# A change to a kernel

A Trainium2 kernel in raw Bass. Each change is traced through the code before it is run; then its result is given, and at the end why.

## The inputs

From the reference program:

~~~python
D_MODEL = 1024
BATCH = 1
SEQ = 256
DEPTH = 2
DEC_BATCH = 8
DEC_SEQ = 16
PAST_LEN = 128
CHUNK = 64
Q_BLOCK = 128
EPS = 1e-6
N_MOD = 6
POOL_GROUPS = 4
POOL_GDIM = 64
POOL_WIDTH = POOL_GROUPS * POOL_GDIM
POOL_WINDOWS = (2, 4, 8, 16)
POOL_HIST = max(POOL_WINDOWS) - 1
GMLP_GROUPS = 4
GMLP_GDIM = 64
GMLP_WIDTH = GMLP_GROUPS * GMLP_GDIM
GMLP_CHUNK = 128
ATT_HEADS = 4
ATT_QK_DIM = 64
ATT_V_DIM = 128
ATT_QK_WIDTH = ATT_HEADS * 2 * ATT_QK_DIM
ATT_WIDTH = ATT_HEADS * ATT_V_DIM
MIX_WIDTH = POOL_WIDTH + GMLP_WIDTH + ATT_WIDTH
IN_WIDTH = POOL_WIDTH + 2 * GMLP_WIDTH + 2 * ATT_QK_WIDTH + ATT_WIDTH
SPLIT_POINTS = (POOL_WIDTH, POOL_WIDTH + GMLP_WIDTH, POOL_WIDTH + 2 * GMLP_WIDTH,
                POOL_WIDTH + 2 * GMLP_WIDTH + ATT_QK_WIDTH,
                POOL_WIDTH + 2 * GMLP_WIDTH + 2 * ATT_QK_WIDTH)
REL_BUCKETS = 32
REL_MAX_DIST = 128
PEER_HEADS = 8
PEER_NKEYS = 128
PEER_EXPERTS = PEER_NKEYS * PEER_NKEYS
PEER_HALF = 128
PEER_TOPK = 16
def setup_inputs(seed: int = 0) -> dict:
    key = jax.random.key(seed)
    ks = jax.random.split(key, 32)
    f32 = jnp.float32
    D = D_MODEL
    def nrm(k, shape, s):
        return jax.random.normal(k, shape, f32) * s
    return {
        'x_prompt': nrm(ks[0], (BATCH, SEQ, D), 1.0),
        'x_sample': nrm(ks[1], (DEC_BATCH, DEC_SEQ, D), 1.0),
        'c_prompt': nrm(ks[2], (BATCH, D), 1.0),
        'c_sample': nrm(ks[3], (DEC_BATCH, D), 1.0),
        'cache_k': nrm(ks[4], (DEPTH, DEC_BATCH, PAST_LEN, ATT_HEADS, 2 * ATT_QK_DIM), 1.0),
        'cache_v': nrm(ks[5], (DEPTH, DEC_BATCH, PAST_LEN, ATT_HEADS, ATT_V_DIM), 1.0),
        'state_pool': nrm(ks[6], (DEPTH, DEC_BATCH, POOL_HIST, POOL_WIDTH), 1.0),
        'rel_bias': nrm(ks[7], (REL_BUCKETS, ATT_HEADS), 0.2),
        'w_ada': nrm(ks[8], (DEPTH, D, N_MOD * D), 0.5 * D ** -0.5),
        'b_ada': nrm(ks[9], (DEPTH, N_MOD * D), 0.02),
        'g_norm': 1.0 + nrm(ks[10], (DEPTH, 2, D), 0.05),
        'w_in': nrm(ks[11], (DEPTH, D, IN_WIDTH), D ** -0.5),
        'w_out': nrm(ks[12], (DEPTH, MIX_WIDTH, D), MIX_WIDTH ** -0.5),
        'w_pool': nrm(ks[13], (DEPTH, POOL_GROUPS, POOL_GDIM, POOL_GDIM), POOL_GDIM ** -0.5),
        's_pool': 1.0 + nrm(ks[14], (DEPTH, POOL_WIDTH), 0.1),
        'g_gv': 1.0 + nrm(ks[15], (DEPTH, GMLP_WIDTH), 0.05),
        'w_s': nrm(ks[16], (DEPTH, GMLP_GROUPS, GMLP_CHUNK, GMLP_CHUNK), GMLP_CHUNK ** -0.5),
        'b_s': 1.0 + nrm(ks[17], (DEPTH, GMLP_GROUPS, GMLP_CHUNK), 0.1),
        'g_qk': 1.0 + nrm(ks[18], (DEPTH, 2, ATT_QK_DIM), 0.05),
        'lam_vecs': nrm(ks[19], (DEPTH, 4, ATT_QK_DIM), 0.1),
        'g_sub': 1.0 + nrm(ks[20], (DEPTH, ATT_WIDTH), 0.05),
        'w_pq': nrm(ks[21], (DEPTH, D, PEER_HEADS * PEER_QDIM), D ** -0.5),
        'sub_keys': nrm(ks[22], (DEPTH, PEER_HEADS, 2, PEER_NKEYS, PEER_HALF), PEER_HALF ** -0.5),
        'u_tab': nrm(ks[23], (DEPTH, PEER_EXPERTS, D), D ** -0.5),
        'v_tab': nrm(ks[24], (DEPTH, PEER_EXPERTS, D), PEER_HEADS ** -0.5),
    }
def setup_inputs(seed=0):
    import zlib
    import numpy as np
    out = dict(_drawn_inputs(seed))
    spreads = {}
    factors = {'s_pool': 2.756, 'lam_vecs': 5.106, 'g_sub': 4.292, 'b_s': 3.014}
    for name, (base, spread) in spreads.items():
        noise = np.random.default_rng([zlib.crc32(name.encode()), seed]).standard_normal(out[name].shape)
        drawn = base * np.exp(spread * noise) if base else spread * noise
        out[name] = __import__('jax').numpy.asarray(drawn.astype(out[name].dtype))
    for name, factor in factors.items():
        out[name] = (out[name] * factor).astype(out[name].dtype)
    return out
~~~

## The kernel

This version passes the check below. Parts that the changes do not touch are left out, as marked.

~~~python
import math
from contextlib import ExitStack
import numpy as np
import concourse.bass as bass
from concourse import mybir
F32 = mybir.dt.float32
R32 = mybir.dt.float32r
BF16 = mybir.dt.bfloat16
U32 = mybir.dt.uint32
ALU = mybir.AluOpType
ACT = mybir.ActivationFunctionType
AX = mybir.AxisListType
DEPTH, D, P = 2, 1024, 128
SEQ, NB, NS, PAST = 256, 8, 16, 128
T = SEQ + NB * NS
TT = T // P
KD = D // P
EPS = 1e-6
HIST = 15
SEG = HIST + NS
LINE = HIST + SEQ + NB * SEG
NMOD = 6
C9 = 1 + NB
H = 4
IN_W = 2304
CHUNK = 64
NK = 256
PH, TOPK, NKEY = 8, 16, 128
QW = PH * 2 * P
NEG = -1e30
BUCKETS = 32
DIST = 512
C_ID, C_ONE, C_BLK, C_MP, C_MS, C_IOTA, C_F128, C_F16, C_SEL, C_CNT = 0, 128, 256, 384, 512, 640, 768, 896, 1024, 1033
C_N = C_CNT + 2 * LINE
Q_BADA, Q_GN, Q_SP, Q_GQK, Q_GSUB, Q_BS, Q_GGV, Q_LAM = 0, 48, 64, 66, 68, 72, 328, 584
Q_N = Q_LAM + 256
UR = 4
PAIR = 2
NTILE = NKEY
PRE = 24
POST = 8
GT = 64
NG = T // GT
TPG = (NTILE - PRE - POST) // NG
TOK = 4
ZG = [(768 + P * n, P) for n in range(8)] + [(P * n, P) for n in range(4)] + [(512, 256), (1792, 256), (2048, 256)]
ZU = [(g, 0) for g in range(12)] + [(g, t) for g in range(12, 15) for t in range(TT)]
ZN = len(ZU)
WG = len(ZG) + KD + 2 * PH
WIN_W = 256
WIN_AT = tuple(range(768, 1792, WIN_W)) + tuple(range(0, 768, WIN_W)) + tuple(range(1792, IN_W, WIN_W))
PIECES = TPG // UR
SOFT = (1, 2, 4, 6)
def build(nc, a, o):
    ctx = ExitStack()
    with ctx:
        here = [(nc.sbuf_base + 63) // 64 * 64]
        def at(name, shape, off, dt=F32):
            return nc.alloc_sbuf_tensor_at(name, [P] + shape, dt, offset=off)
        def own(name, shape, dt=F32):
            size = int(np.prod(shape)) * (2 if dt == BF16 else 4)
            t = at(name, shape, here[0], dt)
            here[0] += (size + 31) // 32 * 32
            return t
        def both(name, shape, off):
            return at(name, shape, off), at(name + "_lo", shape, off, R32)
        cst = own("cst", [C_N])
        par = [own(f"par{l}", [Q_N]) for l in range(DEPTH)]
        xT = own("xT", [KD, T])
        HH = here[0]
        hh = own("hh", [KD, T], R32)
        HT = here[0]
        hT = own("hT", [KD, T])
        hl = at("hl", [KD, T], HT, R32)
        mods = [own(f"mods{l}", [NMOD * KD, C9]) for l in range(DEPTH)]
        IT = here[0]
# ... lines 77 to 86 left out
        wout, wout_lo = both("wout", [KD, D], A0)
# ... lines 88 to 90 left out
        wpq = [both("wpq0", [KD, D], A0 + 32768), both("wpq1", [KD, D], A0)]
# ... lines 92 to 104 left out
        who = [at(f"who{s}", [KD, P], B0 + s * 4096, R32) for s in range(2)]
# ... lines 106 to 112 left out
        sq = at("sq", [KD, T], W1)
# ... lines 114 to 120 left out
        rs = at("rs", [H, T], W1 + 16384)
# ... lines 122 to 134 left out
        uhi = [at(f"uhi{s}", [KD, P], B0 + 63488 + s * 4096, R32) for s in range(2)]
# ... lines 136 to 149 left out
        ps = ctx.enter_context(nc.psum_tensor("ps", [P, 8, 512], F32))
        line_d = nc.dram_tensor("bias_line", (H, DIST), F32, kind="Internal").ap()
        bias_d = nc.dram_tensor("bias_scratch", (P, TT, H, NK), F32, kind="Internal").ap()
        act_d = nc.dram_tensor("act_scratch", (NTILE, P, T), F32, kind="Internal").ap()
        gate_d = nc.dram_tensor("gate_scratch", (NG, P, NTILE, GT), F32, kind="Internal").ap()
        def sem(name):
            return ctx.enter_context(nc.semaphore(name))
        def sems(name, n):
            return [sem(f"{name}{s}") for s in range(n)]
        ld_const, ld_x, ld_small, ld_attn, ld_wout, ld_bias, st_line, st_bias, st_out = (
            sem(n) for n in ("ld_const", "ld_x", "ld_small", "ld_attn", "ld_wout", "ld_bias", "st_line", "st_bias", "st_out"))
        ld_ada, ld_win, ld_wpq = sems("ld_ada", 2), sems("ld_win", 3), sems("ld_wpq", 2)
        ld_u, ld_v, ld_ag = sems("ld_u", UR), sems("ld_v", UR), sems("ld_ag", 2)
        st_a, st_g = sems("st_a", 2), sems("st_g", 2)
        silu_done, adm_pe, adm_ev, ada_used, ada_tr, mods_done = (
            sem(n) for n in ("silu_done", "adm_pe", "adm_ev", "ada_used", "ada_tr", "mods_done"))
        flip_pe, flip_ev, line_pe, line_ev, bias_init, bias_done, zero_done = (
            sem(n) for n in ("flip_pe", "flip_ev", "line_pe", "line_ev", "bias_init", "bias_done", "zero_done"))
        dve_chain = sem("dve_chain")
        w_hi, w_lo, w_used, h_hi, h_lo = (sem(n) for n in ("w_hi", "w_lo", "w_used", "h_hi", "h_lo"))
        sq_done, ss_pe, ms_done, rt_done, h_done, x_done = (
            sem(n) for n in ("sq_done", "ss_pe", "ms_done", "rt_done", "h_done", "x_done"))
        z_pe, z_ev, hist_zero, qpad_zero = sem("z_pe"), sem("z_ev"), sem("hist_zero"), sem("qpad_zero")
        qksq, qkss, qkms, qkrt, qk_done = (sem(n) for n in ("qksq", "qkss", "qkms", "qkrt", "qk_done"))
        pool_d, pool_pe, pool_ev = sem("pool_d"), sem("pool_pe"), sem("pool_ev")
        ws_done, vms_done, vrt_done, vn_done, gm_pe, gm_done = (
            sem(n) for n in ("ws_done", "vms_done", "vrt_done", "vn_done", "gm_pe", "gm_done"))
# ... lines 177 to 179 left out
        osq, oss, oms, ort, o_done, wo_pe = (sem(n) for n in ("osq", "oss", "oms", "ort", "o_done", "wo_pe"))
        q2_pe, q2_ev, sc_pe, sc_ev = sem("q2_pe"), sem("q2_ev"), sem("sc_pe"), sem("sc_ev")
# ... lines 182 to 188 left out
        def counted(eng):
            count = {}
            def step(ins, s):
                ins.then_inc(s, 1)
                count[s.name] = count.get(s.name, 0) + 1
                eng.wait_ge(s, count[s.name])
            return step
        NPAIR = NTILE // PAIR
        QUADS = T // TOK
        W_OUT, W_PQ = len(ZG), len(ZG) + KD
        line8 = [zaE[:, c, HIST + SEQ:LINE].rearrange("p (b s) -> p b s", b=NB) for c in range(2)]
        @block.sync
        def _(sp):
# ... lines 202 to 205 left out
            for n in range(DEPTH * NMOD):
                if n >= 2:
                    sp.wait_ge(ada_used, n - 1)
                sp.dma_start(wada[n % 2][:], a["wada"][n // NMOD, n % NMOD]).then_inc(ld_ada[n % 2], 16)
            sp.dma_start(xT[:], a["xT"]).then_inc(ld_x, 16)
            def load_win(l, n):
                c = slice(WIN_AT[n], WIN_AT[n] + WIN_W)
                sp.dma_start(win[:, :, c], a["win"][l, :, :, c]).then_inc(ld_win[min(n // 2, 2)], 16)
            for n in range(len(WIN_AT)):
                load_win(0, n)
            for l in range(DEPTH):
                L = l + 1
                if l == 0:
                    sp.wait_ge(ada_tr, 2 * DEPTH * NMOD)
                    sp.wait_ge(mods_done, 2 * DEPTH)
                else:
# ... lines 222 to 226 left out
                sp.wait_ge(z_pe, ZN * L)
                sp.wait_ge(st_bias, 16)
                sp.dma_start(bias[:], bias_d).then_inc(ld_attn, 16)
                sp.dma_start(ckT[:], a["ckT"][l]).then_inc(ld_attn, 16)
# ... lines 231 to 235 left out
                for c in range(2):
                    sp.dma_start(o["pool_p"][l, c], zaE[:, c, SEQ:SEQ + HIST]).then_inc(st_out, 16)
                    sp.dma_start(o["pool_s"][l, c], line8[c][:, :, NS:SEG]).then_inc(st_out, 16)
                sp.wait_ge(qk_done, 2 * L)
                sp.dma_start(o["k_out"][l], qkT[:, H:2 * H, :]).then_inc(st_out, 16)
                sp.wait_ge(vn_done, L)
                sp.dma_start(o["gv"][l], zv[:, TT - 1, :]).then_inc(st_out, 16)
                sp.wait_ge(pv_pe, TT * L)
                sp.dma_start(wpq[0][0][:], a["wpq"][l, 0]).then_inc(ld_wpq[0], 16)
                sp.dma_start(skT[:], a["skT"][l]).then_inc(ld_wpq[0], 16)
                sp.wait_ge(wo_pe, KD * L)
                sp.dma_start(wpq[1][0][:], a["wpq"][l, 1]).then_inc(ld_wpq[1], 16)
                ub = NTILE * l
                def load_u(e, s):
                    sp.dma_start(uring[s][0][:], a["uT"][l, bass.ds(e, 1)].rearrange("i d k j -> d (i k) j")).then_inc(ld_u[s], 16)
                sp.wait_ge(st_out, 16 * 9 * L)
                sp.wait_ge(h_done, 2 * L)
                for s in range(UR):
                    load_u(s, s)
                with sp.Fori(0, NTILE // UR - 1) as i:
# ... lines 256 to 258 left out
                def load_v(e, s):
                    sp.dma_start(vring[s][0][:], a["vt"][l, bass.ds(e, 1)].rearrange("i j d -> j (i d)")).then_inc(ld_v[s], 16)
# ... lines 261 to 266 left out
                for n, (lo, hi) in enumerate(zip(cut, cut[1:])):
# ... lines 268 to 271 left out
                    if l + 1 < DEPTH and n < len(WIN_AT):
                        load_win(l + 1, n)
            sp.wait_ge(x_done, 2 * KD * DEPTH)
            sp.dma_start(o["y"], xT[:]).then_inc(st_out, 16)
            sp.wait_ge(st_out, 16 * (DEPTH * 9 + 1))
        @block.gpsimd
        def _(g):
# ... lines 279 to 282 left out
            for l in range(DEPTH):
                L = l + 1
                if l == 0:
                    g.wait_ge(ada_tr, 2 * DEPTH * NMOD)
                else:
                    g.wait_ge(vall_pe, l)
                g.memset(zaE[:, :, 0:HIST], 0.0).then_inc(hist_zero, 1)
                def low(n, raw, lo, hi):
                    g.wait_ge(w_hi, WG * l + n + 1)
                    sub(lo, raw, hi.bitcast(F32), ALU.subtract).then_inc(w_lo, 1)
                for n, (c, w) in enumerate(ZG):
                    low(n, win[:, :, c:c + w], win_lo[:, :, c:c + w], whz[n % 2][:, :, 0:w])
                g.wait_ge(z_pe, ZN * L)
                g.memset(qpad[:], 0.0).then_inc(qpad_zero, 1)
                for n in range(KD):
                    c = slice(n * P, (n + 1) * P)
                    low(W_OUT + n, wout[:, :, c], wout_lo[:, :, c], who[n % 2][:])
                for n in range(2 * PH):
                    raw, lo = wpq[n // PH]
                    c = slice(n % PH * P, (n % PH + 1) * P)
                    low(W_PQ + n, raw[:, :, c], lo[:, :, c], uhi[n % 2][:])
                ub = NTILE * l
                with g.Fori(0, NTILE // UR) as i:
                    for s in range(UR):
                        g.wait_ge(u_hi, UR * i + (s + ub + 1))
                        sub(uring[s][1][:], uring[s][0][:], uhi[s % 2][:].bitcast(F32), ALU.subtract).then_inc(u_lo, 1)
                with g.Fori(0, NTILE // UR) as i:
                    for s in range(UR):
                        g.wait_ge(v_hi, UR * i + (s + ub + 1))
                        sub(vring[s][1][:], vring[s][0][:], vhi[s % 2][:].bitcast(F32), ALU.subtract).then_inc(v_lo, 1)
        @block.scalar
        def _(act):
            step = counted(act)
            def copy(dst, src, **k):
                return act.activation(dst, src, ACT.Copy, **k)
            act.sem_inc(g_ev, 2)
# ... lines 319 to 325 left out
            def toeplitz(q0, nq, t, k0, nk, first):
                src = bass.AP(line_d.tensor, DIST // 2 + first - (nq - 1), [[1, nq], [DIST, H], [1, nk]])
                act.dma_start(brev[q0:q0 + nq, t, :, k0:k0 + nk], src).then_inc(ld_bias, 16)
# ... lines 329 to 333 left out
            for x in range(2 * DEPTH * NMOD):
                act.wait_ge(adm_pe, x + 1)
                if x >= 2:
                    act.wait_ge(ada_tr, x - 1)
                copy(mpart[x % 2][:], ps[:, 2 + x % 2, :]).then_inc(adm_ev, 1)
            act.wait_ge(bias_done, 1)
            act.dma_start(bias_d, bias0[:]).then_inc(st_bias, 16)
            def norm(n):
                if n == 0:
                    act.wait_ge(ld_x, 16)
                    act.wait_ge(ada_tr, 2 * DEPTH * NMOD)
                else:
                    act.wait_ge(x_done, KD * n)
                act.activation(sq[:], xT[:], ACT.Square).then_inc(sq_done, 1)
                act.wait_ge(ms_done, n + 1)
                act.activation(rs[:, 0, :], rs[:, 0, :], ACT.Sqrt).then_inc(rt_done, 1)
                act.wait_ge(h_done, n + 1)
                for c in range(2):
                    copy(hh[:, 4 * c:4 * c + 4], hT[:, 4 * c:4 * c + 4]).then_inc(h_hi, 1)
            for l in range(DEPTH):
                L = l + 1
                def high(n, dst, src):
                    if WG * l + n >= 2:
                        act.wait_ge(w_used, WG * l + n - 1)
                        act.wait_ge(w_lo, WG * l + n - 1)
                    copy(dst, src).then_inc(w_hi, 1)
                def high_in(n):
                    c, w = ZG[n]
                    part = (0, 1, 2)[min(n // 4, 2)]
                    act.wait_ge(ld_win[part], 16 * (2, 2, len(WIN_AT) - 4)[part] * L)
                    high(n, whz[n % 2][:, :, 0:w], win[:, :, c:c + w])
                norm(2 * l)
                act.wait_ge(hist_zero, L)
                high_in(0)
                high_in(1)
                for u, (g, t) in enumerate(ZU):
                    act.wait_ge(z_pe, ZN * l + u + 1)
                    bank = ps[:, u % 4, :]
                    if g < 8:
                        ins = copy(qkT[:, g, :], bank[:, 0:T])
                    elif g < 10:
                        copy(zaE[:, g - 8, HIST:HIST + SEQ], bank[:, 0:SEQ])
# ... lines 376 to 385 left out
                    if u in (3, 7):
                        act.wait_ge(z_ev, ZN * l + u + 1)
                        act.activation(sq[:, u - 3:u + 1, :], qkT[:, u - 3:u + 1, :], ACT.Square).then_inc(qksq, 1)
                    if u in (8, 9):
                        act.wait_ge(qkms, 2 * l + u - 7)
                        act.activation(rs[:], rs[:], ACT.Sqrt).then_inc(qkrt, 1)
                act.wait_ge(vms_done, L)
                act.activation(st[:, 0:12], st[:, 0:12], ACT.Sqrt).then_inc(vrt_done, 1)
                act.wait_ge(lamdot, L)
                act.activation(lam[:, 0:2], lam[:, 0:2], ACT.Exp).then_inc(lamexp, 1)
                for c in range(2):
                    act.wait_ge(pool_pe, 2 * l + c + 1)
                    g = par[l][:, Q_SP + c:Q_SP + c + 1]
                    copy(hT[:, c, 0:SEQ], ps[:, c, 0:SEQ], scale=g)
                    src = ps[:, c, SEQ:SEQ + NB * SEG].rearrange("p (b s) -> p b s", b=NB)[:, :, HIST:SEG]
                    copy(hT[:, c, SEQ:T].rearrange("p (b s) -> p b s", b=NB), src, scale=g).then_inc(pool_ev, 1)
                act.wait_ge(pool_ev, 2 * L)
                act.wait_ge(gm_done, 2 * L)
                copy(hh[:, 0:4], hT[:, 0:4]).then_inc(h_hi, 1)
                for t in range(TT):
                    n = TT * l + t + 1
                    act.wait_ge(mx_done, n)
# ... lines 408 to 410 left out
                    for b in range(2):
                        act.wait_ge(tr_pe, 2 * (n - 1) + b + 1)
                        copy(aT[:, 2 * b:2 * b + 2].rearrange("p h k q -> p (h k q)"), ps[:, b, :]).then_inc(tr_ev, 1)
                    act.wait_ge(pv_pe, n)
                    act.activation(lg[:, 4:6, :].rearrange("p u k -> p (u k)"), ps[:, 2, :], ACT.Square).then_inc(osq, 1)
                    act.wait_ge(oms, n)
                    act.activation(rs2[:], rs2[:], ACT.Sqrt).then_inc(ort, 1)
                act.wait_ge(ld_wout, 16 * L)
                act.wait_ge(st_out, 16 * 9 * L)
                for n in range(KD):
                    if n == 2:
                        act.wait_ge(o_done, TT * L)
                        copy(hh[:, 4:8], hT[:, 4:8]).then_inc(h_hi, 1)
                    high(W_OUT + n, who[n % 2][:], wout[:, :, n * P:(n + 1) * P])
                norm(2 * l + 1)
                def high_pq(n):
                    act.wait_ge(ld_wpq[n // PH], 16 * (2 - n // PH) * L)
                    high(W_PQ + n, uhi[n % 2][:], wpq[n // PH][0][:, :, n % PH * P:(n % PH + 1) * P])
                def scores_out(u):
                    act.wait_ge(sc_pe, 2 * PH * l + u + 1)
                    copy(sc[:, :, u, :], ps[:, 4 + u % 2, 0:T].rearrange("p (t k) -> p t k", t=TT)).then_inc(sc_ev, 1)
                high_pq(0)
                high_pq(1)
                for u in range(2 * PH):
                    act.wait_ge(q2_pe, 2 * PH * l + u + 1)
                    if u >= 2:
                        act.wait_ge(sc_pe, 2 * PH * l + u - 1)
                    copy(q2[u % 2][:], ps[:, u % 2, 0:T]).then_inc(q2_ev, 1)
                    if u + 2 < 2 * PH:
                        high_pq(u + 2)
# ... lines 441 to 444 left out
                def high_u(i, s):
                    act.wait_ge(ld_u[s % UR], 16 * i + (16 * (s // UR) + 16 * (NTILE // UR) * l + 16))
                    if isinstance(i, int) and UR * i + s < 2:
                        act.wait_ge(w_used, WG * L)
                        act.wait_ge(w_lo, WG * L)
                    else:
                        act.wait_ge(u_used, UR * i + (s + ub - 1))
                        act.wait_ge(u_lo, UR * i + (s + ub - 1))
                    copy(uhi[s % 2][:], uring[s % UR][0][:]).then_inc(u_hi, 1)
                def gelu(i, s, first=False):
                    act.wait_ge(u_pe, UR * i + (s + ub + 1))
                    if s % 2 == 0 and not first:
                        act.wait_ge(st_a[s // 2], 16 * i + 16 * (NPAIR // 2) * l)
                    act.activation(aout[s // 2][:, s % 2, :], ps[:, s % 2, 0:T], ACT.Gelu).then_inc(gelu_done, 1)
                    if s % 2:
                        act.wait_ge(gelu_done, UR * i + (s + ub + 1))
                        dst = act_d[bass.ds(UR * i + (s - 1), PAIR)].rearrange("i j t -> j i t")
                        act.dma_start(dst, aout[s // 2][:]).then_inc(st_a[s // 2], 16)
                def softmax(t):
                    act.wait_ge(tvs_done, TT * l + t + 1)
                    act.activation(tv[:], tv[:], ACT.Exp).then_inc(texp_done, 1)
# ... lines 466 to 481 left out
                def store_gates(n, at):
                    src = gst[n % 2][:, bass.ds(at, NKEY // PIECES), :]
                    act.dma_start(gate_d[n, :, bass.ds(at, NKEY // PIECES), :], src).then_inc(st_g[n % 2], 16)
                for n in range(NG):
# ... lines 486 to 489 left out
                    with act.Fori(first, first + PIECES) as i:
                        for s in range(UR):
# ... lines 492 to 494 left out
                            src = ps[:, 2 + s % 2, :].rearrange("p (t i) -> p i t", t=TOK)
                            copy(stage[:, :, bass.ds(UR * TOK * i + TOK * (s - PRE - TPG * n), TOK)], src).then_inc(g_ev, 1)
                            if n and s == 1:
                                store_gates(n - 1, i * (NKEY // PIECES) - first * (NKEY // PIECES))
                    act.wait_ge(g_ev, gb + TPG * (n + 1) + 2)
                def load_ag(p, s):
                    act.dma_start(ain[s][:], act_d[bass.ds(p, PAIR)].rearrange("i j t -> j i t")).then_inc(ld_ag[s], 16)
                    act.dma_start(gin[s][:], gate_d[:, :, bass.ds(p, PAIR), :].rearrange("n j i t -> j n i t")).then_inc(ld_ag[s], 16)
                def high_v(i, s):
                    act.wait_ge(ld_v[s % UR], 16 * i + (16 * (s // UR) + 16 * (NTILE // UR) * l + 16))
                    if isinstance(i, int) and UR * i + s < 2:
                        act.wait_ge(u_used, NTILE * L - 1 + s)
                        act.wait_ge(u_lo, NTILE * L - 1 + s)
                    else:
                        act.wait_ge(v_used, UR * i + (s + ub - 1))
                        act.wait_ge(v_lo, UR * i + (s + ub - 1))
                    copy(vhi[s % 2][:], vring[s % UR][0][:]).then_inc(v_hi, 1)
                def high_w(i, s, first=False):
                    act.wait_ge(wmul, 2 * i + (s + pb + 1))
                    if not first:
                        act.wait_ge(v_pe, UR * i + (2 * s + ub - 2))
                    copy(wvhi[s % 2][:], wv[s % 2][0][:]).then_inc(wv_hi, 1)
                for n, e in enumerate(range(NTILE - POST, NTILE)):
                    if n < PIECES:
# ... lines 519 to 533 left out
                def weigh_pair(i, s, first=False, load=True):
                    high_w(i, s + 1, first)
                    if load:
                        act.wait_ge(wmul, 2 * i + (s + pb + 1))
                        load_ag(UR * i + PAIR * (s + 2), s)
                    high_v(i, 2 * s + 2)
                    high_v(i, 2 * s + 3)
# ... lines 541 to 547 left out
        def _(dve):
# ... lines 549 to 553 left out
            for l in range(DEPTH):
                dve.wait_ge(ada_tr, 2 * NMOD * (l + 1))
                m = mods[l]
                bada = par[l][:, Q_BADA:Q_BADA + NMOD * KD].unsqueeze(2).broadcast_to([P, NMOD * KD, C9])
# ... lines 558 to 565 left out
                step(nc.vector.tensor_copy(bias0[:, n // 2, n % 2 * 2:n % 2 * 2 + 2, :].rearrange("p h k -> p (h k)"), ps[:, 4 + n % 4, :]), flip_ev)
            nc.vector.memset(bias0[0:CHUNK, 0, :, CHUNK:P], NEG)
            step(nc.vector.memset(bias0[0:CHUNK, 1, :, P + CHUNK:NK], NEG), bias_done)
            def low(c, n):
                dve.wait_ge(h_hi, n)
                tt(hl[:, c:c + 4], hT[:, c:c + 4], hh[:, c:c + 4].bitcast(F32), ALU.subtract).then_inc(h_lo, 1)
            def norm(n):
                l, w = n // 2, n % 2
                dve.wait_ge(ss_pe, n + 1)
                step(ts(rs[:, 0, :], ps[:, 4, 0:T], 1.0 / D, EPS, ALU.mult, ALU.add), ms_done)
                dve.wait_ge(rt_done, n + 1)
                step(recip(rs[:, 0, :], rs[:, 0, :]), chain)
                if n == 0:
                    dve.wait_ge(st_bias, 16)
                step(tt(hT[:], xT[:], rs[:, 0:1, :].broadcast_to([P, KD, T]), ALU.mult), chain)
                m = mods[l]
                ash, asc = (3 * w) * KD, (3 * w + 1) * KD
                h4 = hT[:, :, SEQ:T].rearrange("p k (b s) -> p k b s", b=NB)
                scs = m[:, asc:asc + KD, 1:C9].unsqueeze(3).broadcast_to([P, KD, NB, NS])
                shs = m[:, ash:ash + KD, 1:C9].unsqueeze(3).broadcast_to([P, KD, NB, NS])
                for k in range(KD):
                    ts(hT[:, k, 0:SEQ], hT[:, k, 0:SEQ], m[:, asc + k, 0:1], m[:, ash + k, 0:1], ALU.mult, ALU.add)
                step(tt(h4, h4, scs, ALU.mult), chain)
                step(tt(h4, h4, shs, ALU.add), h_done)
                for c in range(2):
                    low(4 * c, 6 * l + 4 * w + c + 1)
            def residual(k, src, m, gate):
                stt(xT[:, k, 0:SEQ], src[:, 0:SEQ], m[:, gate + k, 0:1], xT[:, k, 0:SEQ], ALU.mult, ALU.add)
                gs = m[:, gate + k, 1:C9].unsqueeze(2).broadcast_to([P, NB, NS])
                step(tt(resid[:].rearrange("p (b s) -> p b s", b=NB), src[:, SEQ:T].rearrange("p (b s) -> p b s", b=NB), gs, ALU.mult), chain)
                step(tt(xT[:, k, SEQ:T], xT[:, k, SEQ:T], resid[:], ALU.add), x_done)
            for l in range(DEPTH):
                L = l + 1
# ... lines 599 to 647 left out
                for c in range(2):
                    dve.wait_ge(gm_pe, 2 * l + c + 1)
                    bs = pl[:, Q_BS + c * P:Q_BS + (c + 1) * P]
                    y = hT[:, 2 + c, :]
                    for w, n, src in ((slice(0, SEQ), 2, bs), (slice(SEQ, T), NB, bs[:, 0:NS])):
                        ins = tt(y[:, w].rearrange("p (n i) -> p n i", n=n), ps[:, 2 + c, w].rearrange("p (n i) -> p n i", n=n), src.unsqueeze(1).broadcast_to([P, n, src.shape[1]]), ALU.add)
                    step(ins, chain)
                    step(tt(y, y, zuT[:, c, :], ALU.mult), gm_done)
                low(0, 6 * l + 3)
                dve.wait_ge(pool_pe, 2 * L)
                dve.wait_ge(ld_attn, 16 * 3 * L)
                for t in range(TT):
# ... lines 660 to 680 left out
                    for h in range(H):
                        ins = stt(hT[:, 4 + h, t * P:(t + 1) * P], ps[:, 2, h * P:(h + 1) * P], pl[:, Q_GSUB + h:Q_GSUB + h + 1], rs2[:, h * P:(h + 1) * P], ALU.mult, ALU.mult)
                    step(ins, o_done)
                low(4, 6 * l + 4)
                for k in range(KD):
                    dve.wait_ge(wo_pe, KD * l + k + 1)
                    residual(k, ps[:, 4 + k % 4, :], mods[l], 2 * KD)
                norm(2 * l + 1)
                iota = cst[:, C_IOTA:C_IOTA + NKEY]
                for u in range(2 * PH):
# ... lines 691 to 742 left out
                def onehots(i, s, first):
                    if not first:
                        dve.wait_ge(g_pe, 2 * i + (s - 1 + gb))
                    for k in range(TOK):
                        tok = bass.ds(2 * TOK * i + (TOK * s + k), 1)
                        ts(oh[s][:, k, 0, :], iota, jT[:, tok], gT[:, tok], ALU.is_equal, ALU.mult)
                        ins = ts(oh[s][:, k, 1, :], iota, iT[:, tok], None, ALU.is_equal)
                    ins.then_inc(oh_done, 1)
# ... lines 751 to 756 left out
                def weigh(i, s, first=False):
                    p1 = 2 * i + (s + pb + 1)
                    dve.wait_ge(ld_ag[s], 32 * i + (32 * (NPAIR // 2) * l + 32))
                    if not first:
                        dve.wait_ge(v_pe, UR * i + (2 * s + NTILE * l - 2))
                    av, wo = (x[:].rearrange("p i (n t) -> p i n t", n=NG) for x in (ain[s], wv[s][0]))
                    tt(wo, av, gin[s][:].rearrange("p n i t -> p i n t"), ALU.mult).then_inc(wmul, 1)
                    dve.wait_ge(wv_hi, p1)
                    tt(wv[s][1][:], wv[s][0][:], wvhi[s][:].bitcast(F32), ALU.subtract).then_inc(wv_lo, 1)
                for s in range(2):
                    weigh(0, s, True)
# ... lines 768 to 774 left out
        def _(pe):
# ... lines 776 to 783 left out
            def gather(x):
                pe.wait_ge(adm_ev, x + 1)
                for c in range(4):
                    col = (x % (2 * NMOD) * 4 + c) * C9
                    ins = mm(ps[:, x // (2 * NMOD), col:col + C9], mpart[x % 2][:, c * P:(c + 1) * P], sel, start=True, stop=True)
                ins.then_inc(ada_tr, 1)
            for n in range(DEPTH * NMOD):
                pe.wait_ge(ld_ada[n % 2], 16 * (n // 2 + 1))
# ... lines 792 to 808 left out
            for n in range(2 * TT):
                if n >= 4:
                    pe.wait_ge(flip_ev, n - 3)
                turn = cst[:, C_F16:C_F16 + P] if n // 2 == 2 else cst[:, C_F128:C_F128 + P]
                src = brev[:, n // 2, n % 2 * 2:n % 2 * 2 + 2, :].rearrange("p h k -> p (h k)")
                mm(ps[:, 4 + n % 4, :], turn, src, start=True, stop=True).then_inc(flip_pe, 1)
            def norm(n):
                if n == 0:
                    pe.wait_ge(bias_done, 1)
                pe.wait_ge(sq_done, n + 1)
                for k in range(KD):
                    ins = mm(ps[:, 4, 0:T], ones, sq[:, k, :], start=(k == 0), stop=(k == KD - 1))
                ins.then_inc(ss_pe, 1)
            for l in range(DEPTH):
                L = l + 1
                if l:
                    pe.wait_ge(x_done, 2 * KD * l)
                norm(2 * l)
                if l == 0:
                    pe.wait_ge(mods_done, 4)
                pe.wait_ge(h_lo, 6 * l + 2)
                def qk_squares(g):
                    pe.wait_ge(qksq, 2 * l + g + 1)
                    if g:
                        pe.wait_ge(qkms, 2 * l + 1)
                    for c in range(H):
                        ins = mm(ps[:, 4 + c, 0:T], blk, sq[:, g * H + c, :], start=True, stop=True)
                    ins.then_inc(qkss, 1)
                for u, (g, t) in enumerate(ZU):
                    if u >= 4:
                        pe.wait_ge(z_ev, ZN * l + u - 3)
                    pe.wait_ge(w_hi, WG * l + g + 1)
                    c, w = ZG[g]
                    tok = slice(t * P, (t + 1) * P)
                    wh, out = whz[g % 2], ps[:, u % 4, 0:T] if g < 12 else ps[:, u % 4, 0:256]
                    last = g < 12 or t == TT - 1
                    for k in range(KD):
                        for x in (hh, hl):
                            f = dict(start=(k == 0 and x is hh), stop=False)
                            if g < 12:
                                ins = mm(out, wh[:, k, 0:w], x[:, k, :], **f)
                            else:
                                ins = mm(out, x[:, k, tok], wh[:, k, :], **f)
                    if last:
                        ins.then_inc(w_used, 1)
                    pe.wait_ge(w_lo, WG * l + g + 1)
                    for k in range(KD):
                        wl = win_lo[:, k, c:c + w]
# ... lines 857 to 897 left out
                for t in range(TT):
# ... lines 899 to 914 left out
                    for h in range(H):
# ... lines 916 to 922 left out
                        else:
                            mm(out, vtok[:, 2, v], aT[:, h, 1, :], start=True, stop=True)
                            for b in range(NB):
                                q = slice(NS * b, NS * b + NS)
                                ins = mm(out[:, q], cv[:, b, v], aT[:, h, 0, q], start=False, stop=True, skip_group_check=True)
                    ins.then_inc(pv_pe, 1)
                    pe.wait_ge(osq, n)
                    mm(ps[:, 3, :], ones, lg[:, 4:6, :].rearrange("p u k -> p (u k)"), start=True, stop=True).then_inc(oss, 1)
                def split_chunks(out, n, high, low):
                    pe.wait_ge(w_hi, n + 1)
                    for k in range(KD):
                        mm(out, high[:, k, :], hh[:, k, :], start=(k == 0), stop=False)
                        ins = mm(out, high[:, k, :], hl[:, k, :], start=False, stop=False)
                    ins.then_inc(w_used, 1)
                    pe.wait_ge(w_lo, n + 1)
                    for k in range(KD):
                        ins = mm(out, low[:, k, :], hh[:, k, :], start=False, stop=(k == KD - 1))
                    return ins
                pe.wait_ge(h_lo, 6 * l + 4)
                for c in range(KD):
                    if c >= 4:
                        pe.wait_ge(x_done, 2 * KD * l + c - 3)
                    split_chunks(ps[:, 4 + c % 4, 0:T], WG * l + W_OUT + c, who[c % 2], wout_lo[:, :, c * P:(c + 1) * P]).then_inc(wo_pe, 1)
                pe.wait_ge(x_done, KD * (2 * l + 1))
                norm(2 * l + 1)
                def scores(u):
                    pe.wait_ge(q2_ev, 2 * PH * l + u + 1)
                    if u >= 2:
                        pe.wait_ge(sc_ev, 2 * PH * l + u - 1)
                    for t in range(TT):
                        ins = mm(ps[:, 4 + u % 2, t * P:(t + 1) * P], q2[u % 2][:, t * P:(t + 1) * P], skT[:, u, :], start=True, stop=True)
                    ins.then_inc(sc_pe, 1)
                pe.wait_ge(h_lo, 6 * L)
                for u in range(2 * PH):
                    if u >= 2:
                        pe.wait_ge(q2_ev, 2 * PH * l + u - 1)
                    c = slice(u % PH * P, (u % PH + 1) * P)
                    split_chunks(ps[:, u % 2, 0:T], WG * l + W_PQ + u, uhi[u % 2], wpq[u // PH][1][:, :, c]).then_inc(q2_pe, 1)
                    if u:
                        scores(u - 1)
                scores(2 * PH - 1)
# ... lines 964 to 983 left out
                for t in range(TT):
                    pe.wait_ge(pick_done, TT * l + TT if t == 0 else TT * L)
                    for k in range(3):
                        ins = nc.tensor.transpose(ps[:, 4 + t, k * P:(k + 1) * P], pick[t][:, k, :], idn)
# ... lines 988 to 1024 left out
def buckets():
    r = np.arange(-DIST // 2, DIST // 2)
    n = np.abs(r)
    large = np.minimum(15, 8 + np.floor(2 * np.log2(np.maximum(n, 8) / 8) + 1e-9).astype(int))
    bucket = np.where(r > 0, 16, 0) + np.where(n < 8, n, large)
    return (bucket[None, :] == np.arange(BUCKETS)[:, None]).astype(np.float32)
# ... lines 1031 to 1050 left out
def kernel(x_prompt, x_sample, c_prompt, c_sample, cache_k, cache_v, state_pool, rel_bias, w_ada, b_ada,
# ... lines 1052 to 1055 left out
    A = np.asarray
    con = np.ascontiguousarray
    def chunks(w):
        w = A(w)
        return con(w.reshape(DEPTH, -1, P, w.shape[-1]).transpose(0, 2, 1, 3))
    x = np.concatenate([A(x_prompt).reshape(SEQ, D), A(x_sample).reshape(NB * NS, D)])
    c = np.concatenate([A(c_prompt), A(c_sample)])
    small = [
# ... lines 1064 to 1066 left out
        np.tile(A(g_qk).transpose(0, 2, 1), (1, 2, 1)),
        A(g_sub).reshape(DEPTH, H, P).transpose(0, 2, 1),
        np.repeat(A(b_s).reshape(DEPTH, 2, 2, P), 64, axis=2).transpose(0, 2, 1, 3).reshape(DEPTH, P, 2 * P),
# ... lines 1070 to 1073 left out
    wss = np.tile(A(w_s)[:, :, :NS, :NS].transpose(0, 3, 1, 2), (1, NB, 1, NB))
# ... lines 1075 to 1103 left out
    ins = {n: nc.dram_tensor(f"in_{n}", v.shape, F32, kind="ExternalInput").ap() for n, v in given.items()}
    outs = {n: nc.dram_tensor(f"out_{n}", s, F32, kind="ExternalOutput").ap() for n, s in wanted.items()}
# ... lines 1106 to 1119 left out
~~~

## The check

Each version is built for the chip and then run in the instruction-level simulator with its race detector on. The run must end, and the outputs must be finite and agree with the reference within bounds. A version can fail by a data race, a semaphore race, a deadlock, NaN or inf, wrong values, a read of memory that it has not written, or a refusal by the build. The simulator fills memory that was never written with NaN and refuses most reads of bytes that still belong to an earlier tile.

## Change 1, to the kernel above

~~~diff
--- before.py
+++ after.py
@@ -166,7 +166,7 @@
         flip_pe, flip_ev, line_pe, line_ev, bias_init, bias_done, zero_done = (
             sem(n) for n in ("flip_pe", "flip_ev", "line_pe", "line_ev", "bias_init", "bias_done", "zero_done"))
         dve_chain = sem("dve_chain")
-        w_hi, w_lo, w_used, h_hi, h_lo = (sem(n) for n in ("w_hi", "w_lo", "w_used", "h_hi", "h_lo"))
+        w_hi, w_lo, w_used, h_hi, h_lo, y_hi, y_lo = (sem(n) for n in ("w_hi", "w_lo", "w_used", "h_hi", "h_lo", "y_hi", "y_lo"))
         sq_done, ss_pe, ms_done, rt_done, h_done, x_done = (
             sem(n) for n in ("sq_done", "ss_pe", "ms_done", "rt_done", "h_done", "x_done"))
         z_pe, z_ev, hist_zero, qpad_zero = sem("z_pe"), sem("z_ev"), sem("hist_zero"), sem("qpad_zero")
@@ -249,7 +249,7 @@
                 def load_u(e, s):
                     sp.dma_start(uring[s][0][:], a["uT"][l, bass.ds(e, 1)].rearrange("i d k j -> d (i k) j")).then_inc(ld_u[s], 16)
                 sp.wait_ge(st_out, 16 * 9 * L)
-                sp.wait_ge(h_done, 2 * L)
+                sp.wait_ge(h_done, 2 * KD * L)
                 for s in range(UR):
                     load_u(s, s)
                 with sp.Fori(0, NTILE // UR - 1) as i:
@@ -287,10 +287,16 @@
                 else:
                     g.wait_ge(vall_pe, l)
                 g.memset(zaE[:, :, 0:HIST], 0.0).then_inc(hist_zero, 1)
+                def low_h(n):
+                    for k in range(KD):
+                        g.wait_ge(h_hi, KD * n + k + 1)
+                        sub(hl[:, k], hT[:, k], hh[:, k].bitcast(F32), ALU.subtract).then_inc(h_lo, 1)
                 def low(n, raw, lo, hi):
                     g.wait_ge(w_hi, WG * l + n + 1)
                     sub(lo, raw, hi.bitcast(F32), ALU.subtract).then_inc(w_lo, 1)
                 for n, (c, w) in enumerate(ZG):
+                    if n == 1:
+                        low_h(2 * l)
                     low(n, win[:, :, c:c + w], win_lo[:, :, c:c + w], whz[n % 2][:, :, 0:w])
                 g.wait_ge(z_pe, ZN * L)
                 g.memset(qpad[:], 0.0).then_inc(qpad_zero, 1)
@@ -300,6 +306,8 @@
                 for n in range(2 * PH):
                     raw, lo = wpq[n // PH]
                     c = slice(n % PH * P, (n % PH + 1) * P)
+                    if n == 2:
+                        low_h(2 * l + 1)
                     low(W_PQ + n, raw[:, :, c], lo[:, :, c], uhi[n % 2][:])
                 ub = NTILE * l
                 with g.Fori(0, NTILE // UR) as i:
@@ -338,18 +346,17 @@
                 copy(mpart[x % 2][:], ps[:, 2 + x % 2, :]).then_inc(adm_ev, 1)
             act.wait_ge(bias_done, 1)
             act.dma_start(bias_d, bias0[:]).then_inc(st_bias, 16)
-            def norm(n):
-                if n == 0:
-                    act.wait_ge(ld_x, 16)
-                    act.wait_ge(ada_tr, 2 * DEPTH * NMOD)
-                else:
-                    act.wait_ge(x_done, KD * n)
-                act.activation(sq[:], xT[:], ACT.Square).then_inc(sq_done, 1)
+            def square(n, k):
+                if n:
+                    act.wait_ge(x_done, KD * n + k + 1 - KD)
+                act.activation(sq[:, k, :], xT[:, k, :], ACT.Square).then_inc(sq_done, 1)
+            def root(n):
                 act.wait_ge(ms_done, n + 1)
                 act.activation(rs[:, 0, :], rs[:, 0, :], ACT.Sqrt).then_inc(rt_done, 1)
-                act.wait_ge(h_done, n + 1)
-                for c in range(2):
-                    copy(hh[:, 4 * c:4 * c + 4], hT[:, 4 * c:4 * c + 4]).then_inc(h_hi, 1)
+            def high_h(n):
+                for k in range(KD):
+                    act.wait_ge(h_done, KD * n + k + 1)
+                    copy(hh[:, k], hT[:, k]).then_inc(h_hi, 1)
             for l in range(DEPTH):
                 L = l + 1
                 def high(n, dst, src):
@@ -362,10 +369,17 @@
                     part = (0, 1, 2)[min(n // 4, 2)]
                     act.wait_ge(ld_win[part], 16 * (2, 2, len(WIN_AT) - 4)[part] * L)
                     high(n, whz[n % 2][:, :, 0:w], win[:, :, c:c + w])
-                norm(2 * l)
+                if l == 0:
+                    act.wait_ge(ld_x, 16)
+                    act.wait_ge(ada_tr, 2 * DEPTH * NMOD)
+                for k in range(KD):
+                    if k == KD // 2:
+                        high_in(0)
+                    square(2 * l, k)
+                root(2 * l)
+                high_in(1)
+                high_h(2 * l)
                 act.wait_ge(hist_zero, L)
-                high_in(0)
-                high_in(1)
                 for u, (g, t) in enumerate(ZU):
                     act.wait_ge(z_pe, ZN * l + u + 1)
                     bank = ps[:, u % 4, :]
@@ -401,7 +415,7 @@
                     copy(hT[:, c, SEQ:T].rearrange("p (b s) -> p b s", b=NB), src, scale=g).then_inc(pool_ev, 1)
                 act.wait_ge(pool_ev, 2 * L)
                 act.wait_ge(gm_done, 2 * L)
-                copy(hh[:, 0:4], hT[:, 0:4]).then_inc(h_hi, 1)
+                copy(hh[:, 0:4], hT[:, 0:4]).then_inc(y_hi, 1)
                 for t in range(TT):
                     n = TT * l + t + 1
                     act.wait_ge(mx_done, n)
@@ -420,9 +434,11 @@
                 for n in range(KD):
                     if n == 2:
                         act.wait_ge(o_done, TT * L)
-                        copy(hh[:, 4:8], hT[:, 4:8]).then_inc(h_hi, 1)
+                        for h in range(H):
+                            copy(hh[:, 4 + h], hT[:, 4 + h]).then_inc(y_hi, 1)
                     high(W_OUT + n, who[n % 2][:], wout[:, :, n * P:(n + 1) * P])
-                norm(2 * l + 1)
+                    if n >= 3:
+                        square(2 * l + 1, n - 3)
                 def high_pq(n):
                     act.wait_ge(ld_wpq[n // PH], 16 * (2 - n // PH) * L)
                     high(W_PQ + n, uhi[n % 2][:], wpq[n // PH][0][:, :, n % PH * P:(n % PH + 1) * P])
@@ -431,6 +447,10 @@
                     copy(sc[:, :, u, :], ps[:, 4 + u % 2, 0:T].rearrange("p (t k) -> p t k", t=TT)).then_inc(sc_ev, 1)
                 high_pq(0)
                 high_pq(1)
+                for k in range(KD - 3, KD):
+                    square(2 * l + 1, k)
+                root(2 * l + 1)
+                high_h(2 * l + 1)
                 for u in range(2 * PH):
                     act.wait_ge(q2_pe, 2 * PH * l + u + 1)
                     if u >= 2:
@@ -566,29 +586,33 @@
                 step(nc.vector.tensor_copy(bias0[:, n // 2, n % 2 * 2:n % 2 * 2 + 2, :].rearrange("p h k -> p (h k)"), ps[:, 4 + n % 4, :]), flip_ev)
             nc.vector.memset(bias0[0:CHUNK, 0, :, CHUNK:P], NEG)
             step(nc.vector.memset(bias0[0:CHUNK, 1, :, P + CHUNK:NK], NEG), bias_done)
-            def low(c, n):
-                dve.wait_ge(h_hi, n)
-                tt(hl[:, c:c + 4], hT[:, c:c + 4], hh[:, c:c + 4].bitcast(F32), ALU.subtract).then_inc(h_lo, 1)
+            def low(c, w, n):
+                dve.wait_ge(y_hi, n)
+                tt(hl[:, c:c + w], hT[:, c:c + w], hh[:, c:c + w].bitcast(F32), ALU.subtract).then_inc(y_lo, 1)
             def norm(n):
                 l, w = n // 2, n % 2
+                m = mods[l]
+                ash, asc = (3 * w) * KD, (3 * w + 1) * KD
+                def streams(x, k):
+                    return x[:, k, SEQ:T].rearrange("p (b s) -> p b s", b=NB)
+                def gain(k):
+                    ts(hT[:, k, 0:SEQ], xT[:, k, 0:SEQ], m[:, asc + k, 0:1], None, ALU.mult)
+                    step(tt(streams(hT, k), streams(xT, k), m[:, asc + k, 1:C9].unsqueeze(2).broadcast_to([P, NB, NS]), ALU.mult), chain)
+                if n == 0:
+                    dve.wait_ge(ld_x, 16)
+                    dve.wait_ge(st_bias, 16)
+                for k in range(KD // 2):
+                    gain(k)
                 dve.wait_ge(ss_pe, n + 1)
-                step(ts(rs[:, 0, :], ps[:, 4, 0:T], 1.0 / D, EPS, ALU.mult, ALU.add), ms_done)
+                step(ts(rs[:, 0, :], ps[:, 3 * w, 0:T], 1.0 / D, EPS, ALU.mult, ALU.add), ms_done)
+                for k in range(KD // 2, KD):
+                    gain(k)
                 dve.wait_ge(rt_done, n + 1)
                 step(recip(rs[:, 0, :], rs[:, 0, :]), chain)
-                if n == 0:
-                    dve.wait_ge(st_bias, 16)
-                step(tt(hT[:], xT[:], rs[:, 0:1, :].broadcast_to([P, KD, T]), ALU.mult), chain)
-                m = mods[l]
-                ash, asc = (3 * w) * KD, (3 * w + 1) * KD
-                h4 = hT[:, :, SEQ:T].rearrange("p k (b s) -> p k b s", b=NB)
-                scs = m[:, asc:asc + KD, 1:C9].unsqueeze(3).broadcast_to([P, KD, NB, NS])
-                shs = m[:, ash:ash + KD, 1:C9].unsqueeze(3).broadcast_to([P, KD, NB, NS])
                 for k in range(KD):
-                    ts(hT[:, k, 0:SEQ], hT[:, k, 0:SEQ], m[:, asc + k, 0:1], m[:, ash + k, 0:1], ALU.mult, ALU.add)
-                step(tt(h4, h4, scs, ALU.mult), chain)
-                step(tt(h4, h4, shs, ALU.add), h_done)
-                for c in range(2):
-                    low(4 * c, 6 * l + 4 * w + c + 1)
+                    step(tt(hT[:, k], hT[:, k], rs[:, 0, :], ALU.mult), chain)
+                    ts(hT[:, k, 0:SEQ], hT[:, k, 0:SEQ], m[:, ash + k, 0:1], None, ALU.add)
+                    step(tt(streams(hT, k), streams(hT, k), m[:, ash + k, 1:C9].unsqueeze(2).broadcast_to([P, NB, NS]), ALU.add), h_done)
             def residual(k, src, m, gate):
                 stt(xT[:, k, 0:SEQ], src[:, 0:SEQ], m[:, gate + k, 0:1], xT[:, k, 0:SEQ], ALU.mult, ALU.add)
                 gs = m[:, gate + k, 1:C9].unsqueeze(2).broadcast_to([P, NB, NS])
@@ -653,7 +677,7 @@
                         ins = tt(y[:, w].rearrange("p (n i) -> p n i", n=n), ps[:, 2 + c, w].rearrange("p (n i) -> p n i", n=n), src.unsqueeze(1).broadcast_to([P, n, src.shape[1]]), ALU.add)
                     step(ins, chain)
                     step(tt(y, y, zuT[:, c, :], ALU.mult), gm_done)
-                low(0, 6 * l + 3)
+                low(0, 4, 5 * l + 1)
                 dve.wait_ge(pool_pe, 2 * L)
                 dve.wait_ge(ld_attn, 16 * 3 * L)
                 for t in range(TT):
@@ -681,7 +705,8 @@
                     for h in range(H):
                         ins = stt(hT[:, 4 + h, t * P:(t + 1) * P], ps[:, 2, h * P:(h + 1) * P], pl[:, Q_GSUB + h:Q_GSUB + h + 1], rs2[:, h * P:(h + 1) * P], ALU.mult, ALU.mult)
                     step(ins, o_done)
-                low(4, 6 * l + 4)
+                for h in range(H):
+                    low(4 + h, 1, 5 * l + 2 + h)
                 for k in range(KD):
                     dve.wait_ge(wo_pe, KD * l + k + 1)
                     residual(k, ps[:, 4 + k % 4, :], mods[l], 2 * KD)
@@ -812,21 +837,19 @@
                 turn = cst[:, C_F16:C_F16 + P] if n // 2 == 2 else cst[:, C_F128:C_F128 + P]
                 src = brev[:, n // 2, n % 2 * 2:n % 2 * 2 + 2, :].rearrange("p h k -> p (h k)")
                 mm(ps[:, 4 + n % 4, :], turn, src, start=True, stop=True).then_inc(flip_pe, 1)
-            def norm(n):
-                if n == 0:
-                    pe.wait_ge(bias_done, 1)
-                pe.wait_ge(sq_done, n + 1)
-                for k in range(KD):
-                    ins = mm(ps[:, 4, 0:T], ones, sq[:, k, :], start=(k == 0), stop=(k == KD - 1))
-                ins.then_inc(ss_pe, 1)
+            def square_sum(n, k):
+                pe.wait_ge(sq_done, KD * n + k + 1)
+                ins = mm(ps[:, n % 2 * 3, 0:T], ones, sq[:, k, :], start=(k == 0), stop=(k == KD - 1))
+                if k == KD - 1:
+                    ins.then_inc(ss_pe, 1)
             for l in range(DEPTH):
                 L = l + 1
-                if l:
-                    pe.wait_ge(x_done, 2 * KD * l)
-                norm(2 * l)
                 if l == 0:
+                    pe.wait_ge(bias_done, 1)
                     pe.wait_ge(mods_done, 4)
-                pe.wait_ge(h_lo, 6 * l + 2)
+                for k in range(KD):
+                    square_sum(2 * l, k)
+                pe.wait_ge(ms_done, 2 * l + 1)
                 def qk_squares(g):
                     pe.wait_ge(qksq, 2 * l + g + 1)
                     if g:
@@ -843,6 +866,8 @@
                     wh, out = whz[g % 2], ps[:, u % 4, 0:T] if g < 12 else ps[:, u % 4, 0:256]
                     last = g < 12 or t == TT - 1
                     for k in range(KD):
+                        if u == 0:
+                            pe.wait_ge(h_lo, 2 * KD * l + k + 1)
                         for x in (hh, hl):
                             f = dict(start=(k == 0 and x is hh), stop=False)
                             if g < 12:
@@ -928,9 +953,11 @@
                     ins.then_inc(pv_pe, 1)
                     pe.wait_ge(osq, n)
                     mm(ps[:, 3, :], ones, lg[:, 4:6, :].rearrange("p u k -> p (u k)"), start=True, stop=True).then_inc(oss, 1)
-                def split_chunks(out, n, high, low):
+                def split_chunks(out, n, high, low, ready=None):
                     pe.wait_ge(w_hi, n + 1)
                     for k in range(KD):
+                        if ready:
+                            ready(k)
                         mm(out, high[:, k, :], hh[:, k, :], start=(k == 0), stop=False)
                         ins = mm(out, high[:, k, :], hl[:, k, :], start=False, stop=False)
                     ins.then_inc(w_used, 1)
@@ -938,13 +965,16 @@
                     for k in range(KD):
                         ins = mm(out, low[:, k, :], hh[:, k, :], start=False, stop=(k == KD - 1))
                     return ins
-                pe.wait_ge(h_lo, 6 * l + 4)
+                def y_ready(k):
+                    pe.wait_ge(y_lo, 5 * l + 1 + max(k - 3, 0))
                 for c in range(KD):
                     if c >= 4:
                         pe.wait_ge(x_done, 2 * KD * l + c - 3)
-                    split_chunks(ps[:, 4 + c % 4, 0:T], WG * l + W_OUT + c, who[c % 2], wout_lo[:, :, c * P:(c + 1) * P]).then_inc(wo_pe, 1)
-                pe.wait_ge(x_done, KD * (2 * l + 1))
-                norm(2 * l + 1)
+                    split_chunks(ps[:, 4 + c % 4, 0:T], WG * l + W_OUT + c, who[c % 2], wout_lo[:, :, c * P:(c + 1) * P], None if c else y_ready).then_inc(wo_pe, 1)
+                    if c >= 3:
+                        square_sum(2 * l + 1, c - 3)
+                for k in range(KD - 3, KD):
+                    square_sum(2 * l + 1, k)
                 def scores(u):
                     pe.wait_ge(q2_ev, 2 * PH * l + u + 1)
                     if u >= 2:
@@ -952,12 +982,13 @@
                     for t in range(TT):
                         ins = mm(ps[:, 4 + u % 2, t * P:(t + 1) * P], q2[u % 2][:, t * P:(t + 1) * P], skT[:, u, :], start=True, stop=True)
                     ins.then_inc(sc_pe, 1)
-                pe.wait_ge(h_lo, 6 * L)
+                def h_ready(k):
+                    pe.wait_ge(h_lo, KD * (2 * l + 1) + k + 1)
                 for u in range(2 * PH):
                     if u >= 2:
                         pe.wait_ge(q2_ev, 2 * PH * l + u - 1)
                     c = slice(u % PH * P, (u % PH + 1) * P)
-                    split_chunks(ps[:, u % 2, 0:T], WG * l + W_PQ + u, uhi[u % 2], wpq[u // PH][1][:, :, c]).then_inc(q2_pe, 1)
+                    split_chunks(ps[:, u % 2, 0:T], WG * l + W_PQ + u, uhi[u % 2], wpq[u // PH][1][:, :, c], None if u else h_ready).then_inc(q2_pe, 1)
                     if u:
                         scores(u - 1)
                 scores(2 * PH - 1)
~~~

### Trace

1. The diff, in order.
- Semaphores `y_hi` and `y_lo` are added.
- Sync: the `h_done` target before `load_u` becomes `2 * KD * L`.
- GpSimd: `low_h` writes `hl[:, k]` from `hT`, `hh` and raises `h_lo`. It is called at ZG index 1 and at PQ index 2.
- Scalar: `norm` splits into `square`, `root` and `high_h`, per chunk. `high_in(0)`, `high_in(1)` and two `high_pq` calls move earlier. Y copies raise `y_hi`.
- Vector: `low(c, w, n)` uses `y_hi`/`y_lo`. `norm` applies the gain before the root, in eight chunks. The sum is read from bank `3 * w`.
- Tensor: `square_sum` goes to bank 0 or 3. Per-chunk waits are `h_lo`, `y_ready` and `h_ready`. The whole-buffer `x_done` and `h_lo` waits go.

2. Do the new counts match? `h_done` has 8 increments per norm. Norm 0 gives 1..8, norm 1 gives 9..16, norm 3 gives 25..32. `high_h` waits `KD * n + k + 1`, and sync waits 16 and 32. `h_hi` is the same: `low_h(2 * l + 1)` at l=0, k=0 waits 9. `h_lo`: at z, `2 * KD * l + k + 1` gives 1..8, then 17..24. `h_ready` gives 9..16, then 25..32. These agree with the increments.

3. `y_hi` gets one increment for chunks 0..3 and four for 4..7, so 5 per layer. Vector waits `5 * l + 1`, then `5 * l + 2 + h`: 1, 2, 3, 4, 5 and 6..10. `y_ready` at k=3 waits 1, at k=4 waits 2, at k=7 waits 5. The k=4 matmul reads `hl[:, 4]`, raised second. Output chunks c>0 follow c=0 on the same in-order engine, so they need no repeat. Counts close.

4. `x_done` in `square`: `KD * n + k + 1 - KD`. For n=1, k=0 it is 1, the first residual of layer 0; k=7 is 8. For n=2 it is 9..16, the final residuals; for n=3 it is 17..24. Each square reads only `xT[:, k]`, whose second writer is the stepped `x_done` instruction. The prompt-column write precedes it on strict-FIFO Vector. The old code signalled the same two writes this way.

5. Can the output projection deadlock? Scalar n=3 runs `high(W_OUT + 3)`, which needs `w_used` and `w_lo` through chunk 1, then `square(1, 0)`, which needs `x_done` 1. Tensor finishes c=0..3 with `w_hi` already raised, and Vector gives `x_done` 1 from c=0. Only after c=3 does Tensor wait `sq_done` 9. Middle, n=6: `high` precedes `square(1, 3)`, and Tensor asks for it after c=6. Last, n=7: `square(1, 4)` precedes `high_pq(0)`. Tensor asks for square 5 after its c=7 matmuls. `high_pq(1)` needs `w_used` and `w_lo` through W_OUT+7, which c=7 and GpSimd supply without square 5. No cycle.

6. Can GpSimd stall the cycle at z? It does `low(0)`, then `low_h(0)` on `h_hi` 1..8, then `low(1)`. Scalar issues `high_in(1)` before `high_h`, and for l=0 it has no reuse wait. At l=1 `high_in(1)` asks `w_lo >= WG`, met by layer 0. Tensor u=0 waits `h_lo` 1..8, then `w_lo` 1. At PQ, `low` 0 and 1 need the two `high_pq` calls, which precede `high_h`; `high_pq(2)` waits `q2_pe`, which needs `h_lo`, supplied by `low_h` before `low(W_PQ + 2)`. This moves forward.

7. Bank 3 for odd norms: the last earlier writer is `oss` into `ps[:, 3, :]`, with its result consumed before `o_done`. The first `square_sum` waits `sq_done`, behind `x_done`, hence behind `o_done`. While the group is open, the output chunks use banks 4..7. The PSUM notes in the Trainium skill say a start matmul clears written-bits of its own bank only, so this sum survives the interleaving.

8. Bank 0 for even norms: at n=0 the `gather` columns sit there, and `pe.wait_ge(mods_done, 4)` now comes before the sums. Then z unit 0 also uses bank 0, after `pe.wait_ge(ms_done, 2 * l + 1)`, which gives 1 and 3; the read is norm n=2l, count n+1. At l=1 the sum starts once `x_done` is 9, while residuals 1..7 still read PSUM. The final residual source is left out, so its bank is not shown.

9. `hT` and `hl` share address HT. Does the early gain overwrite operands still in use? In norm 1 the gains follow all eight residuals, and residual 7 waited `wo_pe` 8, raised by the last matmul. The Trainium skill says matmuls complete in program order, so every `hl` read is finished. `hh` is rewritten after `h_done`, later still. In norm 0, `st_bias` is waited before the first gain, as before the old first `hT` write, and `ld_x` is now waited too.

10. In-place `low_h(k)` on GpSimd: Scalar read `hT[:, k]` before `h_hi`, and Vector finished chunk k at `h_done`. Vector then works on k+1, disjoint. The partitions match on every core. Later `hT` writers come behind Tensor, which waited all eight `h_lo`.

11. Vector: `step(recip(...), chain)` fences `rs`. Per chunk, the multiply is stepped before both adds, and both gain parts precede the stepped `tt`. The value is (x·gain)·r + shift, the old formula reordered. Operands are SBUF fp32 or one PSUM read; `[P, 1]` scalars are legal.

12. Lifetimes moved earlier: `sq` chunks are now written while `resid` and `who` are live. `uhi[0]`, `uhi[1]` are written before `sq` chunks 5..7 and `rs`. `whz[0]` is written at n=0 before any `st_bias` ordering. Do they share bytes? W1, B0's size, `whz` and `resid` are placed in left-out lines, so no overlap can be shown. `who` covers B0 to B0+8192 and `uhi` starts at B0+63488. `wpq[0]` starts at A0+32768, past `wout`.

13. Weighing: counts, bank reuse and the wait graph close on printed lines, and no certain fault was met. The riskiest new access is the gain written into `hT` over `hl`, closed by `dve.wait_ge(wo_pe, KD * l + k + 1)` at k=7. The remaining doubt is a race through hidden overlays of step 12. The forecast is a pass.

Verdict before the run: it passes the check (chance of passing: 68 in 100).

### Result

The version passed the check.

## Why change 1 passed

A near version failed with a data race:

~~~text
RaceCondition: Single-core race (core 0)
READ(xT_52) without proper synchronization with prior op WRITE(xT_52) that updates ld_x to 16, but this READ only waited on ld_x >= 0. The prior op is SDMA packets on HWDGE queue of SP (qSPDynamicHW) engines 0,1,2,3,4,5,6,7,8,9,10,11,12,13,14,15 (#18 on engine 0).
Prior Instruction I-194 :  SP DMACopy out=[dt.float32@xT_52_set:[[3072, 128], [1, 3072]]] in=[dt.float32@in_xT_set:[[3072, 128], [1, 3072]]] queue=qSPDynamicHW mode=Copy oob_is_err=True cce_op=AluOpType.bypass single_packet=False ant_dge_precooked=True  update:S[ld_x]+=16
[cut]
~~~

From that version to this one:

~~~diff
--- before.py
+++ after.py
@@ -600,4 +600,5 @@
                     step(tt(streams(hT, k), streams(xT, k), m[:, asc + k, 1:C9].unsqueeze(2).broadcast_to([P, NB, NS]), ALU.mult), chain)
                 if n == 0:
+                    dve.wait_ge(ld_x, 16)
                     dve.wait_ge(st_bias, 16)
                 for k in range(KD // 2):
~~~

The change moves Vector's first read of `xT`. Before it, norm 0 began with `dve.wait_ge(ss_pe, n + 1)`. Tensor raised `ss_pe` only after `sq_done`, and Scalar raised that after `act.wait_ge(ld_x, 16)`, so Vector inherited the load. Now `gain(k)` runs for k = 0..3 ahead of the `ss_pe` wait and reads `xT[:, k, 0:SEQ]`. The added `dve.wait_ge(ld_x, 16)` restores the order directly.

The near version lacks only that line. Its message names a read of `xT` that "only waited on ld_x >= 0" against the sync DMA `I-194`. The reader is cut off; it is likely Vector's first gain. The remaining `st_bias` wait cannot stand in, since Scalar issues that store before it waits `ld_x`. Nor do waits on the `w_ada` path: sync issues those loads before the `xT` load, so their completion says nothing about it, and the Trainium skill's DMA page says that only the full 16 on a DMA's semaphore means its data has landed.

Later norms need no `ld_x` wait: their gains follow Vector's own stepped `xT` residuals. Shared `hT`/`hl` bytes hold too, since residual 7 has waited the last `wo_pe` of the layer before the norm 1 or 3 gains. The rule comes from the code and the message, with the skill page supporting it.

The trace in hindsight. The forecast was right. Recounting gives `h_done` 16 and 32 at the sync waits, `y_lo` 1..5 and 6..10, `sq_done` 9 after c = 3, and `ms_done` 1 and 3, as written. Step 9 decided it: it closed the `hT`/`hl` overlay and noted that "`ld_x` is now waited too", the line that the near version lacks. It gave that line one clause and did not say that the old `ss_pe` chain had carried the load; step 13 ranked the overlay first. Steps 8 and 12 rested on left-out lines, namely the bank of the final residual and the placement of `whz`, `resid` and B0. The pass settles both doubts for the simulator; on a chip they were not run.

To carry over. When a read of DMA-loaded data is moved ahead of a wait that reached the load only through other engines, check that the reading engine waits on the load's own semaphore, or another full chain to it, before the moved read.
